# A change to a kernel

A Trainium2 kernel in raw Bass. Each change is traced through the code before it is run; then its result is given, and at the end why.

## The inputs

From the reference program:

~~~python
D_MODEL = 1024
BATCH = 1
SEQ = 1024
DEPTH = 1
MIX_WIDTH = D_MODEL // 2
HG_KEY_DIM = 128
HG_HEADS = MIX_WIDTH // HG_KEY_DIM
HG_VAL_DIM = MIX_WIDTH // HG_HEADS
HG_KEY_WIDTH = HG_HEADS * HG_KEY_DIM
HG_WIDTH = HG_HEADS * HG_VAL_DIM
HG_CHUNK = 64
DIFF_HEAD_DIM = 64
DIFF_HEADS = MIX_WIDTH // (2 * DIFF_HEAD_DIM)
DIFF_QK_WIDTH = DIFF_HEADS * 2 * DIFF_HEAD_DIM
DIFF_V_WIDTH = DIFF_HEADS * 2 * DIFF_HEAD_DIM
Q_BLOCK = 128
IN_WIDTH = 2 * HG_KEY_WIDTH + 2 * HG_WIDTH + 2 * DIFF_QK_WIDTH + 2 * DIFF_V_WIDTH + 2 * D_MODEL
RMS_EPS = 1e-6
kernel_name = "hybrid_hgrn2_diffattn_gated_block"
_drawn_inputs = setup_inputs
def setup_inputs(seed: int = 0) -> dict:
    key = jax.random.key(seed)
    ks = jax.random.split(key, 20)
    f32 = jnp.float32
    n = lambda k, shape, s: jax.random.normal(k, shape, f32) * s
    return {
        "x": n(ks[0], (BATCH, SEQ, D_MODEL), 1.0),
        "c": n(ks[1], (BATCH, D_MODEL), 1.0),
        "w_ada": n(ks[2], (DEPTH, D_MODEL, 3 * D_MODEL), D_MODEL ** -0.5),
        "b_ada": n(ks[3], (DEPTH, 3 * D_MODEL), 0.01),
        "g_pre": 1.0 + n(ks[4], (DEPTH, D_MODEL), 0.02),
        "g_post": 1.0 + n(ks[5], (DEPTH, D_MODEL), 0.02),
        "w_in": n(ks[6], (DEPTH, D_MODEL, IN_WIDTH), D_MODEL ** -0.5),
        "lb_logits": n(ks[7], (DEPTH + 1, HG_KEY_WIDTH), 0.5),
        "hg_norm_gain": 1.0 + n(ks[8], (DEPTH, HG_WIDTH), 0.02),
        "lambda_q1": n(ks[9], (DEPTH, DIFF_HEAD_DIM), 0.1),
        "lambda_k1": n(ks[10], (DEPTH, DIFF_HEAD_DIM), 0.1),
        "lambda_q2": n(ks[11], (DEPTH, DIFF_HEAD_DIM), 0.1),
        "lambda_k2": n(ks[12], (DEPTH, DIFF_HEAD_DIM), 0.1),
        "diff_norm_gain": 1.0 + n(ks[13], (DEPTH, DIFF_V_WIDTH), 0.02),
        "w_branch_a": n(ks[14], (DEPTH, HG_WIDTH, D_MODEL), HG_WIDTH ** -0.5),
        "w_branch_b": n(ks[15], (DEPTH, DIFF_V_WIDTH, D_MODEL), DIFF_V_WIDTH ** -0.5),
        "w_out": n(ks[16], (DEPTH, D_MODEL, D_MODEL), D_MODEL ** -0.5),
    }
def setup_inputs(seed=0):
    import zlib
    import numpy as np
    out = dict(_drawn_inputs(seed))
    spreads = {}
    factors = {'b_ada': 3.826,
     'g_pre': 3.243,
     'g_post': 13.595,
     'hg_norm_gain': 31.342,
     'lambda_q1': 27.691,
     'lambda_k1': 41.558,
     'lambda_k2': 37.352,
     'diff_norm_gain': 38.007,
     'lambda_q2': 8.0}
    for name, (base, spread) in spreads.items():
        noise = np.random.default_rng([zlib.crc32(name.encode()), seed]).standard_normal(out[name].shape)
        drawn = base * np.exp(spread * noise) if base else spread * noise
        out[name] = __import__('jax').numpy.asarray(drawn.astype(out[name].dtype))
    for name, factor in factors.items():
        out[name] = (out[name] * factor).astype(out[name].dtype)
    return out
~~~

## The kernel

This version passes the check below. Parts that the changes do not touch are left out, as marked.

~~~python
from contextlib import ExitStack
import numpy as np
import concourse.bass as bass
from concourse import mybir
ALU = mybir.AluOpType
ACT = mybir.ActivationFunctionType
AX_X = mybir.AxisListType.X
F32 = mybir.dt.float32
F32R = mybir.dt.float32r
I32 = mybir.dt.int32
P = 128
D = 1024
S = 1024
KT = D // P
NT = S // P
HALF = 512
HEADS = 4
MIX = 512
LEVELS = [1, 2, 4, 8, 16, 32, 64]
EPS = 1e-6
LAM_INIT = 0.8 - 0.6 * 1.0
NEG = -1e30
BIG = 2.0 ** 64
DOWN = 2.0 ** -8
UP = 2.0 ** 16
RS = 2.0 ** -12
OVER = P / (RS * 2.0 ** 128)
RS_HALF = 2.0 ** -6
SCRATCH = 1024
BASE = {"q": 0, "f": 512, "i": 1024, "hg": 1536, "dq": 2048, "dk": 2560, "dv": 3072, "dg": 3584,
        "ma": 4096, "mb": 5120}
PAIRS = [("f", "q"), ("i", "hg"), ("dv", "dq"), ("dk", "dg")]
GROUPS = 4 * (HEADS + 2)
PROD = 7
STEPS = GROUPS * PROD
ROUND = 4 * PROD
M1, M2, M6, M5, M7, M3, M4 = range(PROD)
COPIED = (M1, M6, M5, M4)
ADDED = (M2, M7, M3)
def tile_of(g, j):
    r, pair = divmod(g, 4)
    if r < HEADS:
        return PAIRS[pair][j], r
    return ("ma" if r == HEADS else "mb"), 2 * pair + j
def at_product(r, kind_pair, x):
    return PROD * (4 * r + kind_pair) + x
def use(n):
    return n - 6
def slot(v):
    return v % 4 if v < 8 else (v - 8) % 3
def ring_at(v):
    return v - 3 if v < 11 else v - 2
def high_on_act(g):
    return g >= 2
def act_highs(v):
    return v - use(2 * PROD)
def pool_highs(v):
    return v
def act_reads(n):
    return sum((m % PROD) in COPIED for m in range(n + 1))
def dve_reads(n):
    return sum((m % PROD) in ADDED for m in range(2 * PROD, n + 1))
SLOTS = 2 * STEPS
ROUND_SLOTS = 2 * ROUND
ROWS = [7, 6, 5, 4, 3, 2, 1, 0]
QK_AT = [2, 7, 12, 17, 22, 27, 32, 36]
EXP_AT = [4, 9, 14, 19, 24, 29, 34, 37]
COMB_AT = [6, 11, 16, 21, 26, 31, 35, 39]
TR_AT = [(8, 9), (13, 14), (18, 19), (23, 24), (28,), (33,), (37,), (41,)]
PV_AT = [11, 17, 21, 26, 31, 35, 39, 43]
DVT_AT = (0, 3)
SSB_AT = (34, 51)
CLIPB_AT, SQB_AT, OVERB_AT, ROOTB_AT, FINB_AT = (30, 48), (31, 49), (42, 53), (45, 55), (46, 57)
GATEB_AT, MULB_AT = (10, 13), (11, 14)
F_AT = (10, 13)
LEV_AT = [18, 23, 28, 32, 37, 41, 45, 48]
VT_AT, KT_AT, ST_AT, O_AT, SSA_AT = (21, 26), (50, 51), (53, 54), (56, 57), (61, 63)
CLIPA_AT, SQA_AT, OVERA_AT, ROOTA_AT, FINA_AT = (58, 59), (59, 60), (63, 70), (73, 73), (75, 76)
GATEA_AT, MULA_AT = (25, 28), (26, 29)
GATEA_0, MULA_0 = (30, 33), (31, 34)
SUM_HIGH_AT = {16: M6, 20: M5, 24: M7, 28: M4}
SUM_LOW_AT = {17: M6, 21: M5, 33: M7, 38: M4}
ADA_G_AT = [30, 34, 36, 39, 42, 45, 50, 52]
EVICT_AT = {19: (2, 0), 23: (2, 1), 27: (3, 0), 29: (3, 1)}
PIECES = [(0, 2), (2, 4), (4, 8)]
def units(m):
    out = []
    for h in range(HEADS):
        s = m - ROUND_SLOTS * (h + 1)
        for name, at in (("dvt", DVT_AT), ("ssb", SSB_AT)):
            out += [(name, h, z) for z in range(2) if s == at[z]]
        for p, i in enumerate(ROWS):
            if s == PV_AT[p]:
                out.append(("pv", h, i))
            if s == QK_AT[p]:
                out.append(("qk", h, i))
            out += [("tr", h, 2 * i + half) for half, at in enumerate(TR_AT[p]) if s == at]
# ... lines 98 to 104 left out
def attention(m, at):
    return [(h, z) for h in range(HEADS) for z in range(len(at)) if m == ROUND_SLOTS * (h + 1) + at[z]]
def recurrence(m, at, first=None):
    return [(h, z) for h in range(HEADS) for z in range(len(at))
            if m == ROUND_SLOTS * h + (first if first and h == 0 else at)[z]]
ORDER = [u for m in range(SLOTS) for u in units(m)]
AT = {u: n for n, u in enumerate(ORDER)}
BANK_Y = {"ssa": "act", "pv": "act", "kt": "act", "o": "act", "lev": "dve", "st": "dve"}
BANK_X = {"tr": "act", "vt": "act", "dvt": "act", "ssb": "act"}
def row_no(h, i):
    return NT * h + NT - 1 - i
def before(u, names):
    return sum(x[0] in names for x in ORDER[:AT[u]])
def y_act(u):
    return before(u, [k for k, e in BANK_Y.items() if e == "act"])
def y_dve(u):
    return before(u, [k for k, e in BANK_Y.items() if e == "dve"])
def x_act(u):
    return before(u, list(BANK_X))
Y_ALL_ACT = sum(BANK_Y.get(u[0]) == "act" for u in ORDER)
Y_ALL_DVE = sum(BANK_Y.get(u[0]) == "dve" for u in ORDER)
X_ALL = sum(u[0] in BANK_X for u in ORDER)
def tr_count(rows):
    h, p = divmod(rows, NT)
    return 12 * h + p + min(p, 4)
def build(nc, x, c, w_ada, b_ada, g_pre, g_post, w_in, lb_logits, hg_norm_gain, lambda_q1, lambda_k1,
          lambda_q2, lambda_k2, diff_norm_gain, w_branch_a, w_branch_b, w_out, out):
    ctx = ExitStack()
    with ctx:
        BLOCK = 4096
        START = SCRATCH + 128
        def block_at(name, at, n=1, dt=F32, shape=None):
            return nc.alloc_sbuf_tensor_at(name, shape or [P, int(n * 1024)], dt, offset=START + int(at * BLOCK))
# ... lines 138 to 140 left out
        ADA_AT = [[8 + kk / 2 for kk in range(KT)], [12 + kk / 2 for kk in range(KT)],
# ... lines 142 to 160 left out
        f2 = block_at("f2", 41, 0.5)
# ... lines 162 to 169 left out
        p1 = block_at("p1", 49)
# ... lines 171 to 173 left out
        ob = block_at("ob", 53)
        sig = block_at("sig", 54, 0.5)
# ... lines 176 to 179 left out
        Y_AT = [36, 38, 40, 41, 43, 37, 39, 42]
# ... lines 181 to 187 left out
        wb_raw = [block_at(f"wb_raw{z}", 28 + z / 2, 0.5) for z in range(2)]
        wb_hi = [block_at(f"wb_hi{z}", 29 + z / 2, 0.5, F32R) for z in range(2)]
        wb_lo = [block_at(f"wb_lo{z}", 52 + z / 2, 0.5, F32R) for z in range(2)]
        WO_RAW = [24, 25, 26, 27, 12, 13, 14, 15]
        WO_HI = [0, 1, 2, 3, 4, 5, 6, 7]
# ... lines 193 to 200 left out
        def small(name, n, dt=F32):
            t = nc.alloc_sbuf_tensor_at(name, [P, n], dt, offset=small_at[0])
            small_at[0] += 4 * ((n + 7) // 8 * 8)
            return t
        ident = small("ident", P)
        causal = small("causal", P)
        ones = small("ones", P)
# ... lines 208 to 210 left out
        def col(n):
            used[0] += n
            return cols[:, used[0] - n:used[0]]
# ... lines 214 to 216 left out
        VECS = used[0]
# ... lines 218 to 229 left out
        o_dram = [nc.dram_tensor(f"o_kept{b}", [HEADS, P, S], F32).ap() for b in "ab"]
        pj = [ctx.enter_context(nc.psum_tensor(f"pj{n}", [P, HALF], F32)) for n in range(2)]
        sp = ctx.enter_context(nc.psum_tensor("sp", [P, 2, 1024], F32))
        bx = ctx.enter_context(nc.psum_tensor("bx", [P, HALF], F32))
        by = ctx.enter_context(nc.psum_tensor("by", [P, HALF], F32))
        def sem(name):
            return ctx.enter_context(nc.semaphore(name))
# ... lines 237 to 274 left out
        s_gm = sem("s_gm")
        s_ms = sem("s_ms")
        s_unit = {n: sem("s_u_" + n) for n in ("ssa", "pv", "tr", "ssb", "vt", "lev", "kt", "dvt", "st", "o", "br", "qk")}
# ... lines 278 to 285 left out
        s_sqb = sem("s_sqb")
        s_clipa, s_clipb = sem("s_clipa"), sem("s_clipb")
# ... lines 288 to 291 left out
        s_obh = sem("s_obh")
# ... lines 293 to 296 left out
        s_wb = [sem(f"s_wb{z}") for z in range(2)]
        s_wbhi = sem("s_wbhi")
# ... lines 299 to 330 left out
        XT_BANKS = [0, 1, 2, 3, 4, 5, 6, 0, 4, 5, 6, 4, 5, 6, 4, 5]
        xt_bank = [[first_banks[j][th] for th in range(2) for j in range(4)][n] for n in XT_BANKS]
        def part(t, n):
            return t[:, n * HALF:(n + 1) * HALF]
        def home(g, j, half):
            name, n = tile_of(g, j)
            buf = {"f": f, "q": q, "i": stage, "hg": gate_a, "dq": dq, "dk": dk, "dv": stage, "dg": gate_b,
                   "ma": y[n % KT], "mb": sb[n % KT]}[name]
            return part(buf, half)
        def y_free(eng, e):
            eng.wait_ge(s_unit["o"], 2 * HEADS)
            if e == 4:
                eng.wait_ge(s_unit["dvt"], 2 * HEADS)
            elif e == 5:
                eng.wait_ge(s_unit["ssa"], 2 * HEADS)
            elif e in (3, 7):
                eng.wait_ge(s_oah, 2 * HEADS)
        @block.sync
        def _(sp_):
            def load_w(g):
                for m in range(4):
                    j, kh = divmod(m, 2)
                    name, n = tile_of(g, j)
                    base = BASE[name] + P * n
                    sp_.dma_start(w_raw[g % 2][m][:, :].rearrange("p (k n) -> p k n", k=4),
                                  w_in_v[:, 4 * kh:4 * kh + 4, base:base + P]).then_inc(s_wq[g % 2][m], 16)
            def load_wb(m):
                b, mm = divmod(m, KT)
                if m >= 2:
                    sp_.wait_ge(s_wblo, m - 1)
                src = (w_branch_a if b == 0 else w_branch_b)[0].rearrange("(k p) n -> p k n", p=P)
                sp_.dma_start(wb_raw[m % 2][:, :].rearrange("p (k n) -> p k n", k=HEADS),
                              src[:, :, mm * P:(mm + 1) * P]).then_inc(s_wb[m % 2], 16)
            def load_half(g, kh):
                for j in range(2):
                    name, n = tile_of(g, j)
                    base = BASE[name] + P * n
                    sp_.dma_start(w_raw[g][2 * j + kh][:, :].rearrange("p (k n) -> p k n", k=4),
                                  w_in_v[:, 4 * kh:4 * kh + 4, base:base + P]).then_inc(s_wq[g][2 * j + kh], 16)
# ... lines 370 to 438 left out
        N_IDENT = 10 + 1
        N_CONST = 10 + 2 + 6 + 6
        @block.gpsimd
        def _(pool):
            def select(view, pattern, base, mult, fill, op=ALU.is_ge):
                pool.affine_select(out=view, in_=view, compare_op=op, fill=fill, base=base,
                                   pattern=pattern, channel_multiplier=mult).then_inc(s_const, 1)
                done[0] += 1
# ... lines 447 to 459 left out
            def combine(dst, a, b, op):
                if sums[0]:
                    pool.wait_ge(s_wsum, sums[0])
                pool.tensor_tensor(dst[:, :], a[:, :], b[:, :], op).then_inc(s_wsum, 1)
                sums[0] += 1
                pool.wait_ge(s_wsum, sums[0])
            def ring_free(v):
                if v >= 4:
                    pool.wait_ge(s_proj, ring_at(v))
            def high(v, raw):
                pool.tensor_copy(w_hi[slot(v)][:, :], raw[:, :]).then_inc(s_whi, 1)
            def low(v, g, raw):
                if high_on_act(g):
                    pool.wait_ge(s_whj, act_highs(v) + 1)
                else:
                    pool.wait_ge(s_whi, pool_highs(v) + 1)
                pool.tensor_tensor(w_lo[slot(v)][:, :], raw[:, :], w_hi[slot(v)][:, :].bitcast(F32),
                                   ALU.subtract).then_inc(s_wlo, 1)
            def split(v, g, raw):
                if not high_on_act(g):
                    high(v, raw)
                low(v, g, raw)
            def first_sum(g):
                for e in (0, 2):
                    pool.wait_ge(s_wq[g % 2][e], 16 * (g // 2 + 1))
                combine(w_raw[g % 2][2], w_raw[g % 2][0], w_raw[g % 2][2], ALU.subtract)
# ... lines 486 to 523 left out
            def wb_low(m):
                z = m % 2
                if m < 2:
                    pool.wait_ge(s_kept[0], 16 * HEADS)
                pool.wait_ge(s_wbhi, m + 1)
                pool.tensor_tensor(wb_lo[z][:, :], wb_raw[z][:, :], wb_hi[z][:, :].bitcast(F32),
                                   ALU.subtract).then_inc(s_wblo, 1)
            def wo_low(kk):
                pool.wait_ge(s_wohi, kk + 1)
                pool.tensor_tensor(wo_lo[kk][:, :], wo_raw[kk][:, :], wo_hi[kk][:, :].bitcast(F32),
                                   ALU.subtract).then_inc(s_wolo, 1)
# ... lines 535 to 544 left out
        def _(pe):
            def unit(u):
# ... lines 547 to 555 left out
                if name == "qk":
                    i = n
                    pe.wait_ge(s_pja, act_reads(at_product(h, 2, M4)))
                    pe.wait_ge(s_pjd, dve_reads(at_product(h, 3, M3)))
                    w = (i + 1) * P
# ... lines 561 to 591 left out
                elif name == "lev":
                    if n == 0:
                        pe.wait_ge(s_f, 2 * h + 2)
                        pe.wait_ge(s_pja, act_reads(at_product(h, 0, M4)))
                        if h:
                            pe.wait_ge(s_pjd, dve_reads(at_product(h, 0, M7)))
                    else:
                        pe.wait_ge(s_upd, 8 * h + n)
# ... lines 600 to 619 left out
                        cs = slice(cc * P, (cc + 1) * P)
                        last = pe.matmul(by[:, (cc % 4) * P:(cc % 4 + 1) * P], kt[:, cs], v_tok[:, cs], start=True, stop=True)
                elif name == "o":
                    pe.wait_ge(s_yd, y_dve(("st", h, 1)) + 1)
                    for cc in range(4 * n, 4 * n + 4):
                        cs = slice(cc * P, (cc + 1) * P)
                        dst = by[:, (cc % 4) * P:(cc % 4 + 1) * P]
                        last = pe.matmul(dst, v_tok[:, cs], sc[:, cs], start=True, stop=(cc == 0))
                        if cc > 0:
                            last = pe.matmul(dst, st[:, (cc - 1) * P:cc * P], q[:, cs], start=False, stop=True)
                elif name == "ssa":
                    pe.wait_ge(s_sqa, 2 * h + n + 1)
                    last = pe.matmul(by[:, :], ones[:, :], k[:, n * HALF:(n + 1) * HALF], start=True, stop=True)
                elif name == "ssb":
                    pe.wait_ge(s_sqb, 2 * h + n + 1)
                    last = pe.matmul(bx[:, :], ones[:, :], sig[:, :], start=True, stop=True)
                last.then_inc(s_unit[name], 1)
            pe.wait_ge(s_const, N_IDENT)
            pe.wait_ge(s_small, 7 * 16)
            pe.transpose(mod_bank[:, 0:VECS], vec_rows[0:VECS, :], ident[0:VECS, 0:VECS]).then_inc(s_vect, 1)
            def x_block(n):
                half, kk = divmod(n, KT)
                if n == 0:
                    pe.wait_ge(s_xna, 4)
                elif n == KT:
                    pe.wait_ge(s_xnb, 4)
                if n == 7:
                    pe.wait_ge(s_xt, 1)
                elif n >= 8:
                    pe.wait_ge(s_xt, n - 3 if n < 11 else n - 2)
                for t in range(4):
# ... lines 651 to 653 left out
            def mod_columns(p):
                a, b = PIECES[p]
                pe.wait_ge(s_acc, KT * (p + 1))
                if p:
                    pe.wait_ge(s_mod, p)
                for z in range(2):
                    for e in range(a, b):
                        c0 = 2 * P * a + z * P * (b - a) + P * (e - a)
                        last = pe.matmul(mod_bank[:, KT * z + e:KT * z + e + 1], acc[:, c0:c0 + P], ones[:, 0:1],
                                         start=True, stop=True)
                last.then_inc(s_modp, 1)
            def first_product(j, kh, th, kk):
                ks = slice(kk * P, (kk + 1) * P)
                v = 4 * kh + j
                bank, wh, wl = first_banks[j][th], w_hi[slot(v)][:, ks], w_lo[slot(v)][:, ks]
                m = ((M1, M7), (M2, M3))[kh][th]
                first, last = kh == 0 and kk == 0, kh == 1 and kk == 3
                pe.matmul(bank, wh, part(b_hi[m], kk), start=first, stop=False, skip_group_check=True)
                pe.matmul(bank, wh, part(b_lo[m], kk), start=False, stop=False, skip_group_check=True)
                return pe.matmul(bank, wl, part(b_hi[m], kk), start=False, stop=last, skip_group_check=True)
# ... lines 674 to 806 left out
        def _(act):
# ... lines 808 to 812 left out
            def square(t):
                act.wait_ge(s_xl[t], 16)
                if t:
                    act.wait_ge(s_ssx, t)
                act.activation(sq_x[:, :], x_in[:, t * D:(t + 1) * D], ACT.Square,
                               accum_out=ss_x[:, t:t + 1]).then_inc(s_ssx, 1)
            def root(half):
                act.wait_ge(s_rx, half + 1)
                r = r_x[:, 4 * half:4 * half + 4]
                act.activation(r, r, ACT.Sqrt, scale=RS_HALF * RS_HALF).then_inc(s_rsq, 1)
            def scale_x(t):
                x_t = x_in[:, t * D:(t + 1) * D]
                act.activation(x_t, x_t, ACT.Copy, scale=r_x[:, t:t + 1]).then_inc(s_xnb, 1)
            def x_out(n):
                half, kk = divmod(n, KT)
                act.wait_ge(s_xtr, n + 1)
                act.activation(part(xq[kk // 4][half], kk % 4), xt_bank[n], ACT.Copy).then_inc(s_xt, 1)
            HI_OF = ((M1, M7), (M2, M3))
            def affine(e):
                kh, th, kk = e // 8, e // 4 % 2, e % 4
                t = part(xq[kh][th], kk)
                act.wait_ge(s_xt, KT * th + 4 * kh + kk + 1)
                act.activation(t, t, ACT.Identity, scale=mod_s[:, 4 * kh + kk:4 * kh + kk + 1],
                               bias=mod_b[:, 4 * kh + kk:4 * kh + kk + 1]).then_inc(s_b, 1)
            def block_high(e):
                kh, th, kk = e // 8, e // 4 % 2, e % 4
                act.wait_ge(s_b, e + 1)
                act.activation(part(b_hi[HI_OF[kh][th]], kk), part(xq[kh][th], kk), ACT.Copy).then_inc(s_bh, 1)
            def blocks(e0, e1):
                affine(e0)
                for e in range(e0 + 1, e1):
                    affine(e)
                    block_high(e - 1)
                block_high(e1 - 1)
# ... lines 847 to 883 left out
            def first_out(j, th):
                if th:
                    act.wait_ge(s_proj, 5 + j)
                else:
                    act.wait_ge(s_first, j + 1)
                act.activation(part((f, q, stage, gate_a)[j], th), first_banks[j][th], ACT.Copy).then_inc(s_pja, 1)
            def sum_high(m, raw):
                act.activation(b_hi[m][:, :], raw[:, :], ACT.Copy).then_inc(s_bhi[m], 1)
            def event(n):
                g, m = divmod(n, PROD)
# ... lines 894 to 898 left out
                if m == M1:
                    if g > 2:
                        act.wait_ge(s_pjd, dve_reads(n - PROD + M7 - M1))
                    act.activation(snap_a[:, :], bank[:, :], ACT.Copy).then_inc(s_pja, 1)
                elif m == M6:
                    if g > 2:
                        act.wait_ge(s_pjd, dve_reads(n - PROD + M3 - M6))
                    act.activation(snap_b[:, :], bank[:, :], ACT.Copy).then_inc(s_pja, 1)
                elif m == M5:
                    act.wait_ge(s_pjd, dve_reads(n + M2 - M5))
                    act.activation(snap_a[:, :], bank[:, :], ACT.Copy).then_inc(s_pja, 1)
                else:
                    name, e = tile_of(g, 1)
# ... lines 912 to 920 left out
                    elif name == "dg" and r:
                        act.wait_ge(s_obh, 2 * r)
                    elif name == "dg":
                        act.wait_ge(s_t3, 1)
                    elif name == "ma":
                        y_free(act, e)
                    elif name == "mb":
                        act.wait_ge(s_obh, 2 * HEADS)
                    act.activation(dst, bank[:, :], ACT.Sigmoid if name == "mb" else ACT.Copy).then_inc(s_pja, 1)
            gates = [0]
            def gate_sig(gate, half):
                if gates[0]:
                    act.wait_ge(s_gm, gates[0])
                act.activation(sig[:, :], part(gate, half), ACT.Sigmoid).then_inc(s_gs, 1)
                gates[0] += 1
            def forget(r, half):
                if r:
                    act.wait_ge(s_unit["ssa"], 2 * r)
                    act.wait_ge(s_pjd, dve_reads(at_product(r, 0, M3 if half else M2)))
                    act.activation(part(k, half), part(f, half), ACT.Sigmoid, scale=-1.0).then_inc(s_fp, 1)
                    act.activation(part(f, half), part(f, half), ACT.Sigmoid).then_inc(s_fp, 1)
                    act.wait_ge(s_fp, 4 * r + 2 * half)
                else:
                    bank = first_banks[0][half]
                    if half:
                        act.wait_ge(s_proj, 5)
                    else:
                        act.wait_ge(s_first, 1)
                    act.activation(part(k, half), bank, ACT.Sigmoid, scale=-1.0).then_inc(s_fp, 1)
                    act.activation(part(f, half), bank, ACT.Sigmoid).then_inc(s_pja, 1)
                    act.wait_ge(s_fp, half + 1)
                    act.wait_ge(s_pja, 2 * half + 1)
                act.activation(part(k, half), part(k, half), ACT.Copy, scale=one_less_lb[:, r:r + 1])
                act.activation(part(f, half), part(f, half), ACT.Identity, scale=one_less_lb[:, r:r + 1],
                               bias=lb[:, r:r + 1]).then_inc(s_f, 1)
            def merge_gate(g, m, j, half):
                if m == M4:
                    act.wait_ge(s_pja, act_reads(PROD * g + m))
                else:
                    act.wait_ge(s_pjd, dve_reads(PROD * g + m))
                act.activation(home(g, j, half), home(g, j, half), ACT.Sigmoid).then_inc(s_ms, 1)
            def weight_high(n):
# ... lines 963 to 973 left out
                else:
                    act.wait_ge(s_wsum, sums + {M6: 3, M5: 4, M7: 1, M3: 5}[m])
                raw = {M1: a11, M2: a12, M6: w_sum[slot(v)], M5: a11, M7: a21, M3: a12, M4: a22}[m]
                act.activation(w_hi[slot(v)][:, :], raw[:, :], ACT.Copy).then_inc(s_whj, 1)
            def exps(h, i):
                w = (i + 1) * P
                no = row_no(h, i)
                act.wait_ge(s_max, no + 1)
                act.activation(nm[:, 2 * (i % 2):2 * (i % 2) + 2], mx[:, 0:2], ACT.Copy, scale=-0.125).then_inc(s_nm, 1)
                act.wait_ge(s_nm, no + 1)
                for m in range(2):
# ... lines 985 to 989 left out
                    act.activation(dst[:, 0:w], sp[:, m, 0:w], ACT.Exp, bias=nm[:, 2 * (i % 2) + m:2 * (i % 2) + m + 1],
                                   scale=0.125, accum_out=den[:, 2 * (i % 2) + m:2 * (i % 2) + m + 1]).then_inc(s_exp, 1)
            def unit(u):
                name, h, n = u
                if name == "tr":
# ... lines 995 to 997 left out
                    if half == 0 and row_no(h, i) > 0:
                        act.wait_ge(s_unit["pv"], row_no(h, i))
                    act.activation(at[:, half * HALF:half * HALF + w], bx[:, 0:w], ACT.Copy).then_inc(s_xa, 1)
                elif name == "pv":
                    act.wait_ge(s_unit["pv"], row_no(h, n) + 1)
                    if n == ROWS[0] and h:
                        act.wait_ge(s_kept[1], 16 * h)
                    act.activation(ob[:, n * P:(n + 1) * P], by[:, 0:P], ACT.Copy).then_inc(s_ya, 1)
                elif name == "vt":
                    act.wait_ge(s_unit["vt"], 2 * h + n + 1)
                    act.activation(part(v_tok, n), bx[:, :], ACT.Copy).then_inc(s_xa, 1)
                elif name == "dvt":
                    act.wait_ge(s_unit["dvt"], 2 * h + n + 1)
                    if h == 0:
                        act.wait_ge(s_t3, 1)
                    act.activation(part(va_tok, n), bx[:, :], ACT.Copy).then_inc(s_xa, 1)
                elif name == "kt":
                    act.wait_ge(s_unit["kt"], 2 * h + n + 1)
                    act.activation(part(kt, n), by[:, :], ACT.Copy).then_inc(s_ya, 1)
                elif name == "o":
                    act.wait_ge(s_unit["o"], 2 * h + n + 1)
                    if n == 0 and h:
                        act.wait_ge(s_kept[0], 16 * h)
                    act.activation(part(oa, n), by[:, :], ACT.Copy).then_inc(s_ya, 1)
                elif name == "ssa":
                    act.wait_ge(s_unit["ssa"], 2 * h + n + 1)
                    act.activation(part(rms, n), by[:, :], ACT.Copy, scale=UP * RS / P, bias=EPS * RS).then_inc(s_ya, 1)
                elif name == "ssb":
                    act.wait_ge(s_unit["ssb"], 2 * h + n + 1)
                    act.activation(sig[:, :], bx[:, :], ACT.Copy, scale=UP * RS / P, bias=EPS * RS).then_inc(s_xa, 1)
            def o_high(b):
                act.wait_ge(s_or[b], 16 * HEADS)
                act.wait_ge(s_proj, use(STEPS - PROD + (M2 if b == 0 else M7)) + 1)
                for h in range(HEADS):
                    act.activation(o_hi[b][:, h * S:(h + 1) * S], o_raw[b][h][:, :], ACT.Copy).then_inc(s_ohi[b], 1)
            forget(0, 0)
            first_out(1, 0)
            forget(0, 1)
            first_out(1, 1)
            for m in range(2 * PROD, SLOTS + 2):
                n, z = divmod(m, 2)
                for h, e in attention(m, ROOTB_AT):
                    act.wait_ge(s_rvb, 2 * h + e + 1)
                    act.activation(sig[:, :], sig[:, :], ACT.Sqrt).then_inc(s_rtb, 1)
                if m in EVICT_AT:
                    first_out(*EVICT_AT[m])
                if z == 0 and n > 2 * PROD:
                    event(n - 1)
                if z == 0 and 2 * PROD <= n + 2 < STEPS and high_on_act((n + 2) // PROD):
                    weight_high(n + 2)
                if m < SLOTS:
                    for u in units(m):
                        unit(u)
                for h, e in recurrence(m, GATEA_AT, GATEA_0):
# ... lines 1052 to 1054 left out
                    elif e == 0:
                        act.wait_ge(s_pjd, dve_reads(at_product(h, 1, M7)))
                        gate_sig(gate_a, 1)
                    else:
                        act.wait_ge(s_pja, act_reads(at_product(h, 1, M4)))
                        gate_sig(gate_a, 0)
                for h, e in attention(m, GATEB_AT):
                    if h and e == 0:
                        act.wait_ge(s_obh, 2 * h)
                    if e == 0:
                        act.wait_ge(s_pjd, dve_reads(at_product(h, 3, M7)))
                        gate_sig(gate_b, 1)
                    else:
                        act.wait_ge(s_pja, act_reads(at_product(h, 3, M4)))
                        gate_sig(gate_b, 0)
                for h, e in recurrence(m, F_AT):
                    forget(h, e)
                g, x = divmod(n, PROD)
                if z == 1 and x == 0 and g > 4 * (HEADS + 1):
                    for p, j, half in ((M2, 0, 0), (M7, 1, 1), (M3, 0, 1)):
                        merge_gate(g - 1, p, j, half)
                if z == 1 and x in (1, 2, 3, 4) and 4 * (HEADS + 1) <= g < GROUPS:
                    merge_gate(g - 4, *((M2, 0, 0), (M4, 1, 0), (M7, 1, 1), (M3, 0, 1))[x - 1])
                for h, p in attention(m, EXP_AT):
                    exps(h, ROWS[p])
                for h, e in recurrence(m, SQA_AT):
                    act.wait_ge(s_clipa, 2 * h + e + 1)
                    act.activation(part(k, e), part(k, e), ACT.Square, scale=DOWN).then_inc(s_sqa, 1)
                for h, e in recurrence(m, ROOTA_AT):
                    act.wait_ge(s_rva, 2 * h + e + 1)
                    act.activation(part(rms, e), part(rms, e), ACT.Sqrt).then_inc(s_rta, 1)
                for h, e in attention(m, SQB_AT):
                    act.wait_ge(s_clipb, 2 * h + e + 1)
                    act.activation(sig[:, :], sig[:, :], ACT.Square, scale=DOWN).then_inc(s_sqb, 1)
                if m in SUM_HIGH_AT:
                    e = SUM_HIGH_AT[m]
                    if e == M6:
                        act.wait_ge(s_t2, 4)
                    elif e == M5:
                        act.wait_ge(s_t1, 4)
                    elif e == M7:
                        act.wait_ge(s_t3, 1)
                    else:
                        act.wait_ge(s_t4, 1)
                    sum_high(e, b_raw[e])
                if m == 59:
                    act.wait_ge(s_lamd, 1)
                    act.activation(lam_exp, lam_sum, ACT.Exp).then_inc(s_lame, 1)
                if m == 2 * (STEPS - PROD + M2 + 3):
                    o_high(0)
                if m == 2 * (STEPS - PROD + M7 + 2):
                    o_high(1)
            def wb_high(m):
                z = m % 2
                act.wait_ge(s_wb[z], 16 * (m // 2 + 1))
                if m >= 2:
                    act.wait_ge(s_unit["br"], 2 * (m - 1))
                act.activation(wb_hi[z][:, :], wb_raw[z][:, :], ACT.Copy).then_inc(s_wbhi, 1)
            wb_high(0)
            wb_high(1)
            def wo_high(kk):
                act.wait_ge(s_wo[kk], 16)
                if kk == 4:
                    act.wait_ge(s_unit["br"], 16)
                act.activation(wo_hi[kk][:, :], wo_raw[kk][:, :], ACT.Copy).then_inc(s_wohi, 1)
            for n in range(4 * KT):
                if n % 2 == 0 and 2 <= n < 4 * KT - 2:
                    wb_high(n // 2 + 1)
                if n in (2, 4, 6, 8):
                    if n == 2:
                        act.wait_ge(s_olo[0], HEADS)
                    wo_high(n // 2 - 1)
                if n in (18, 20, 22, 24):
                    wo_high(4 + (n - 18) // 2)
                if n == 18:
                    act.wait_ge(s_gb, 1)
                    act.activation(gp_row[:, 0:HALF], pj[0][:, :], ACT.Copy)
                    act.activation(gp_row[:, HALF:D], pj[1][:, :], ACT.Copy).then_inc(s_gpr, 1)
                if n >= 16 and n % 2 == 1:
                    m = (n - 16) // 2
                    act.wait_ge(s_ysum, 2 * (m + 1))
                    act.activation(y_hi[m][:, :], y[m][:, :], ACT.Copy).then_inc(s_yhi, 1)
            def root_o(t):
                act.wait_ge(s_ro, t + 1)
                act.activation(r_o[:, t:t + 1], r_o[:, t:t + 1], ACT.Sqrt, scale=RS_HALF * RS_HALF).then_inc(s_rsqo, 1)
            for t in range(NT - 1):
                act.wait_ge(s_y2, t + 1)
                if t:
                    act.wait_ge(s_y2s, t)
                act.activation(sq_o[:, :], sp[:, t % 2, :], ACT.Square, accum_out=ss_o[:, t:t + 1]).then_inc(s_y2s, 1)
                root_o(t)
            for n in range(2):
# ... lines 1147 to 1152 left out
        def _(dve):
            seq = [0]
            def then(ins):
                seq[0] += 1
                ins.then_inc(s_dv, 1)
                dve.wait_ge(s_dv, seq[0])
# ... lines 1159 to 1166 left out
            def norm(half):
                dve.wait_ge(s_ssx, 4 * half + 4)
                ts = slice(4 * half, 4 * half + 4)
                then(dve.tensor_scalar(ss_x[:, ts], ss_x[:, ts], RS / D, EPS * RS, ALU.mult, ALU.add))
                dve.reciprocal(r_x[:, ts], ss_x[:, ts]).then_inc(s_rx, 1)
            def scale_x(t):
                x_t = x_in[:, t * D:(t + 1) * D]
                dve.tensor_scalar(x_t, x_t, r_x[:, t:t + 1], None, ALU.mult).then_inc(s_xna, 1)
            def add_ada(p, kk):
                a, b = PIECES[p]
                part_acc = acc[:, 2 * P * a:2 * P * b]
                if kk % 2 == 0:
                    dve.wait_ge(s_ada[p % 2][kk // 2], 64 if p == 2 else 32)
                if kk == 0:
                    dve.tensor_scalar(part_acc, ada[p][kk][:, :], c_silu[:, 0:1], None, ALU.mult).then_inc(s_acc, 1)
                else:
                    dve.wait_ge(s_acc, KT * p + kk)
                    dve.scalar_tensor_tensor(out=part_acc, in0=ada[p][kk][:, :], scalar=c_silu[:, kk:kk + 1], in1=part_acc,
                                             op0=ALU.mult, op1=ALU.add).then_inc(s_acc, 1)
            def mod_piece(p):
                a, b = PIECES[p]
                dve.wait_ge(s_modp, p + 1)
                psum = mod_bank[:, 0:2 * KT].rearrange("p (z e) -> p z e", z=2)
                then(dve.tensor_tensor(mod_both[:, :, a:b], psum[:, :, a:b], b_both[:, :, a:b], ALU.add))
                dve.scalar_tensor_tensor(out=mod_s[:, a:b], in0=mod_1[:, a:b], scalar=1.0, in1=pre_col[:, a:b], op0=ALU.add,
                                         op1=ALU.mult).then_inc(s_mod, 1)
            LO_OF = ((M1, M7), (M2, M3))
            def block_low(e):
                kh, th, kk = e // 8, e // 4 % 2, e % 4
                m = LO_OF[kh][th]
                dve.wait_ge(s_bh, e + 1)
                dve.tensor_tensor(part(b_lo[m], kk), part(xq[kh][th], kk), part(b_hi[m], kk).bitcast(F32),
                                  ALU.subtract).then_inc(s_bl, 1)
# ... lines 1200 to 1234 left out
            for kk in range(4):
                dve.tensor_tensor(part(b_raw[M5], kk), part(xq[0][1], kk), part(xq[0][0], kk), ALU.subtract).then_inc(s_t1, 1)
                block_low(8 + kk)
            dve.wait_ge(s_t1, 4)
            for kk in range(4):
                block_low(12 + kk)
            for kk in range(4):
                dve.tensor_tensor(part(b_raw[M6], kk), part(xq[1][1], kk), part(b_raw[M5], kk), ALU.subtract).then_inc(s_t2, 1)
            dve.wait_ge(s_t2, 4)
            dve.tensor_tensor(b_raw[M4][:, :], xq[1][0][:, :], b_raw[M6][:, :], ALU.subtract).then_inc(s_t4, 1)
            dve.wait_ge(s_proj, 4)
            dve.tensor_tensor(b_raw[M7][:, :], xq[1][1][:, :], xq[0][1][:, :], ALU.subtract).then_inc(s_t3, 1)
            def sum_low(m, raw):
                dve.wait_ge(s_bhi[m], 1)
                dve.tensor_tensor(b_lo[m][:, :], raw[:, :], b_hi[m][:, :].bitcast(F32), ALU.subtract).then_inc(s_blo[m], 1)
# ... lines 1250 to 1252 left out
            def event(n):
# ... lines 1254 to 1266 left out
                elif name == "i":
                    dve.wait_ge(s_blo[M6], 1)
                elif name == "dv":
                    dve.wait_ge(s_unit["vt"], 2 * (r + 1))
# ... lines 1271 to 1278 left out
                elif name == "dg" and r:
                    dve.wait_ge(s_obh, 2 * (r - 1) + 1)
                elif name == "dg":
                    dve.wait_ge(s_t3, 1)
                elif name == "ma":
                    y_free(dve, e)
                elif name == "mb":
                    dve.wait_ge(s_obh, 2 * HEADS)
                dve.wait_ge(s_proj, use(n) + 1)
                dve.wait_ge(s_pja, act_reads({M2: n - 1, M7: n - 1, M3: n - 3}[m]))
                dve.tensor_tensor(home(g, j, half), pj[n % 2][:, :], snap[:, :], ALU.add).then_inc(s_pjd, 1)
            gates = [0]
            def gate_mul(gate, half):
                gates[0] += 1
                dve.wait_ge(s_gs, gates[0])
                dve.tensor_tensor(part(gate, half), part(gate, half), sig[:, :], ALU.mult).then_inc(s_gm, 1)
            fs = {1: f[:, :], 2: f2[:, :], 4: f[:, 0:256], 8: f[:, 256:384], 16: f[:, 384:448], 32: f[:, 448:480],
                  64: f64_, 128: f128_}
            def update(g):
                pairs = fs[g].rearrange("p (b s) -> p b s", s=2)
                qv = q[:, :].rearrange("p (b s j) -> p b s j", s=2, j=g)[:, :, 1, :]
                kv = k[:, :].rearrange("p (b s j) -> p b s j", s=2, j=g)[:, :, 0, :]
                shape = [P, 512 // g, g]
                dve.tensor_tensor(qv, qv, pairs[:, :, 0:1].to_broadcast(shape), ALU.mult)
                dve.tensor_tensor(kv, kv, pairs[:, :, 1:2].to_broadcast(shape), ALU.mult).then_inc(s_upd, 1)
            def unit(u):
# ... lines 1305 to 1335 left out
                            ins = dve.tensor_copy(dst, by[0:64, :].rearrange("p (c j) -> p c j", c=NT))
                        else:
                            for z in range(2):
                                zp = slice(64 * z, 64 * z + 64)
                                dst = sc[zp, :].rearrange("p (c y b s j) -> p c y b s j", c=NT, y=2, s=2, j=g)[:, :, z, :, 1, :]
                                mask = masks[n - 1][zp, 32 * z:32 * z + 32].bitcast(I32).rearrange("p (a b j) -> p a b j", a=1, j=g)
                                src = by[zp, 0:NT * 32].rearrange("p (c b j) -> p c b j", c=NT, j=g)
                                ins = dve.copy_predicated(dst, mask.to_broadcast([64, NT, 32 // g, g]), src)
                        ins.then_inc(s_yd, 1)
                        pairs = fs[g].rearrange("p (b s) -> p b s", s=2)
                        then(dve.tensor_tensor(fs[2 * g], pairs[:, :, 0], pairs[:, :, 1], ALU.mult))
                elif name == "st":
                    dve.wait_ge(s_unit["st"], 2 * h + n + 1)
                    if n == 0:
                        dve.wait_ge(s_upd, 8 * h + 8)
                    else:
                        dve.wait_ge(s_yd, y_dve(("st", h, 0)) + 1)
                    for cc in range(4 * n, min(4 * n + 4, NT - 1)):
                        dst, src = st[:, cc * P:(cc + 1) * P], by[:, (cc % 4) * P:(cc % 4 + 1) * P]
                        if cc == 0:
                            ins = dve.tensor_copy(dst, src)
                        else:
                            ins = dve.scalar_tensor_tensor(out=dst, in0=st[:, (cc - 1) * P:cc * P], scalar=f128_[:, cc:cc + 1],
                                                           in1=src, op0=ALU.mult, op1=ALU.add)
                        if cc == min(4 * n + 3, NT - 2):
                            ins.then_inc(s_yd, 1)
                        else:
                            then(ins)
            def clip_a(h, n):
                dve.wait_ge(s_ya, y_act(("o", h, n)) + 1)
                dve.tensor_scalar(part(k, n), part(oa, n), BIG, -BIG, ALU.min, ALU.max).then_inc(s_clipa, 1)
            def clip_b(h, e):
                dve.wait_ge(s_ya, y_act(("pv", h, 0 if e else 4)) + 1)
                dve.wait_ge(s_gm, gates[0])
                if h or e:
                    dve.wait_ge(s_obh, 2 * h + e)
                dve.tensor_scalar(sig[:, :], part(ob, 1 - e), BIG, -BIG, ALU.min, ALU.max).then_inc(s_clipb, 1)
            def over(buf, done):
                then(dve.reciprocal(buf, buf))
                dve.scalar_tensor_tensor(out=buf, in0=buf, scalar=OVER, in1=buf, op0=ALU.is_gt, op1=ALU.mult).then_inc(done, 1)
            def combine(h, i):
                w, pair = (i + 1) * P, 2 * (i % 2)
                dve.wait_ge(s_exp, 2 * row_no(h, i) + 2)
                then(dve.reciprocal(rden[:, 0:2], den[:, pair:pair + 2]))
                then(dve.tensor_scalar(p1[:, 0:w], p1[:, 0:w], rden[:, 1:2], neg_lam, ALU.mult, ALU.mult))
                dve.scalar_tensor_tensor(out=p0[i % 2][:, 0:w], in0=p0[i % 2][:, 0:w], scalar=rden[:, 0:1], in1=p1[:, 0:w],
                                         op0=ALU.mult, op1=ALU.add).then_inc(s_comb, 1)
            def finish(o, root, gain, gate, done):
                then(dve.tensor_tensor(o, o, root, ALU.mult))
                dve.scalar_tensor_tensor(out=o, in0=o, scalar=gain, in1=gate, op0=ALU.mult, op1=ALU.mult).then_inc(done, 1)
            def o_low(b):
                for h in range(HEADS):
                    dve.wait_ge(s_ohi[b], h + 1)
                    if h == 0:
                        dve.wait_ge(s_proj, use(STEPS - PROD + (M6 if b == 0 else M3)) + 1)
                    cut = slice(h * S, (h + 1) * S)
                    dve.tensor_tensor(o_lo[b][:, cut], o_raw[b][h][:, :], o_hi[b][:, cut].bitcast(F32),
                                      ALU.subtract).then_inc(s_olo[b], 1)
            for m in range(2 * PROD, SLOTS + 2):
# ... lines 1395 to 1420 left out
                for h, e in attention(m, OVERB_AT):
                    dve.wait_ge(s_xa, x_act(("ssb", h, e)) + 1)
                    over(sig[:, :], s_rvb)
                if m in ADA_G_AT:
# ... lines 1425 to 1451 left out
            def y_low(m):
                dve.wait_ge(s_yhi, m + 1)
                dve.tensor_tensor(y_lo[m][:, :], y[m][:, :], y_hi[m][:, :].bitcast(F32),
                                  ALU.subtract).then_inc(s_ylo, 1)
            for n in range(4 * KT):
# ... lines 1457 to 1460 left out
                elif n == 2 * KT:
                    dve.wait_ge(s_ms, 28)
                    dve.wait_ge(s_pja, act_reads(STEPS - 1))
                dve.wait_ge(s_unit["br"], n + 1)
                bank = br_banks[n % 4]
                if b == 0:
# ... lines 1467 to 1474 left out
            def norm_o(t):
                if t == NT - 1:
                    dve.wait_ge(s_y2s, NT + 1)
                    then(dve.tensor_tensor(ss_o[:, t:t + 1], ss_o[:, t:t + 1], t_o, ALU.add))
                else:
                    dve.wait_ge(s_y2s, t + 1)
                then(dve.tensor_scalar(ss_o[:, t:t + 1], ss_o[:, t:t + 1], RS / D, EPS * RS, ALU.mult, ALU.add))
                dve.reciprocal(r_o[:, t:t + 1], ss_o[:, t:t + 1]).then_inc(s_ro, 1)
                dve.wait_ge(s_rsqo, t + 1)
# ... lines 1484 to 1503 left out
_INS = ["x", "c", "w_ada", "b_ada", "g_pre", "g_post", "w_in", "lb_logits", "hg_norm_gain", "lambda_q1", "lambda_k1",
        "lambda_q2", "lambda_k2", "diff_norm_gain", "w_branch_a", "w_branch_b", "w_out"]
def kernel(**inputs):
# ... lines 1507 to 1510 left out
    for name in _INS:
        a = np.ascontiguousarray(inputs[name])
        arrays[f"in_{name}"] = a
        args.append(nc.dram_tensor(f"in_{name}", a.shape, mybir.dt.from_np(a.dtype), kind="ExternalInput").ap())
    out = nc.dram_tensor("out_x", inputs["x"].shape, F32, kind="ExternalOutput").ap()
# ... lines 1516 to 1519 left out
~~~

## The check

Each version is built for the chip and then run in the instruction-level simulator with its race detector on. The run must end, and the outputs must be finite and agree with the reference within bounds. A version can fail by a data race, a semaphore race, a deadlock, NaN or inf, wrong values, a read of memory that it has not written, or a refusal by the build. The simulator fills memory that was never written with NaN and refuses most reads of bytes that still belong to an earlier tile.

## Change 1, to the kernel above

~~~diff
--- before.py
+++ after.py
@@ -67,10 +67,10 @@
 EXP_AT = [4, 9, 14, 19, 24, 29, 34, 37]
 COMB_AT = [6, 11, 16, 21, 26, 31, 35, 39]
 TR_AT = [(8, 9), (13, 14), (18, 19), (23, 24), (28,), (33,), (37,), (41,)]
-PV_AT = [11, 17, 21, 26, 31, 35, 39, 43]
+PV_AT = [11, 16, 21, 26, 30, 35, 39, 43]
 DVT_AT = (0, 3)
-SSB_AT = (34, 51)
-CLIPB_AT, SQB_AT, OVERB_AT, ROOTB_AT, FINB_AT = (30, 48), (31, 49), (42, 53), (45, 55), (46, 57)
+SSB_AT = (34, 48)
+CLIPB_AT, SQB_AT, OVERB_AT, ROOTB_AT, FINB_AT = (30, 45), (31, 46), (42, 50), (45, 53), (46, 54)
 GATEB_AT, MULB_AT = (10, 13), (11, 14)
 F_AT = (10, 13)
 LEV_AT = [18, 23, 28, 32, 37, 41, 45, 48]
@@ -79,7 +79,7 @@
 GATEA_AT, MULA_AT = (25, 28), (26, 29)
 GATEA_0, MULA_0 = (30, 33), (31, 34)
 SUM_HIGH_AT = {16: M6, 20: M5, 24: M7, 28: M4}
-SUM_LOW_AT = {17: M6, 21: M5, 33: M7, 38: M4}
+SUM_LOW_AT = {17: M6, 21: M5, 32: M7, 36: M4}
 ADA_G_AT = [30, 34, 36, 39, 42, 45, 50, 52]
 EVICT_AT = {19: (2, 0), 23: (2, 1), 27: (3, 0), 29: (3, 1)}
 PIECES = [(0, 2), (2, 4), (4, 8)]
@@ -632,7 +632,7 @@
                     last = pe.matmul(by[:, :], ones[:, :], k[:, n * HALF:(n + 1) * HALF], start=True, stop=True)
                 elif name == "ssb":
                     pe.wait_ge(s_sqb, 2 * h + n + 1)
-                    last = pe.matmul(bx[:, :], ones[:, :], sig[:, :], start=True, stop=True)
+                    last = pe.matmul(bx[:, :], ones[:, :], (sig, p1)[n][:, 0:HALF], start=True, stop=True)
                 last.then_inc(s_unit[name], 1)
             pe.wait_ge(s_const, N_IDENT)
             pe.wait_ge(s_small, 7 * 16)
@@ -1024,12 +1024,20 @@
                     act.activation(part(rms, n), by[:, :], ACT.Copy, scale=UP * RS / P, bias=EPS * RS).then_inc(s_ya, 1)
                 elif name == "ssb":
                     act.wait_ge(s_unit["ssb"], 2 * h + n + 1)
+                    if n:
+                        act.wait_ge(s_obh, 2 * h + 1)
                     act.activation(sig[:, :], bx[:, :], ACT.Copy, scale=UP * RS / P, bias=EPS * RS).then_inc(s_xa, 1)
             def o_high(b):
                 act.wait_ge(s_or[b], 16 * HEADS)
                 act.wait_ge(s_proj, use(STEPS - PROD + (M2 if b == 0 else M7)) + 1)
                 for h in range(HEADS):
                     act.activation(o_hi[b][:, h * S:(h + 1) * S], o_raw[b][h][:, :], ACT.Copy).then_inc(s_ohi[b], 1)
+            def wb_high(m):
+                z = m % 2
+                act.wait_ge(s_wb[z], 16 * (m // 2 + 1))
+                if m >= 2:
+                    act.wait_ge(s_unit["br"], 2 * (m - 1))
+                act.activation(wb_hi[z][:, :], wb_raw[z][:, :], ACT.Copy).then_inc(s_wbhi, 1)
             forget(0, 0)
             first_out(1, 0)
             forget(0, 1)
@@ -1085,7 +1093,8 @@
                     act.activation(part(rms, e), part(rms, e), ACT.Sqrt).then_inc(s_rta, 1)
                 for h, e in attention(m, SQB_AT):
                     act.wait_ge(s_clipb, 2 * h + e + 1)
-                    act.activation(sig[:, :], sig[:, :], ACT.Square, scale=DOWN).then_inc(s_sqb, 1)
+                    t = (sig, p1)[e][:, 0:HALF]
+                    act.activation(t, t, ACT.Square, scale=DOWN).then_inc(s_sqb, 1)
                 if m in SUM_HIGH_AT:
                     e = SUM_HIGH_AT[m]
                     if e == M6:
@@ -1104,14 +1113,8 @@
                     o_high(0)
                 if m == 2 * (STEPS - PROD + M7 + 2):
                     o_high(1)
-            def wb_high(m):
-                z = m % 2
-                act.wait_ge(s_wb[z], 16 * (m // 2 + 1))
-                if m >= 2:
-                    act.wait_ge(s_unit["br"], 2 * (m - 1))
-                act.activation(wb_hi[z][:, :], wb_raw[z][:, :], ACT.Copy).then_inc(s_wbhi, 1)
-            wb_high(0)
-            wb_high(1)
+                if m in (SLOTS - 4, SLOTS - 2):
+                    wb_high((m - SLOTS + 4) // 2)
             def wo_high(kk):
                 act.wait_ge(s_wo[kk], 16)
                 if kk == 4:
@@ -1366,10 +1369,11 @@
                 dve.tensor_scalar(part(k, n), part(oa, n), BIG, -BIG, ALU.min, ALU.max).then_inc(s_clipa, 1)
             def clip_b(h, e):
                 dve.wait_ge(s_ya, y_act(("pv", h, 0 if e else 4)) + 1)
-                dve.wait_ge(s_gm, gates[0])
-                if h or e:
-                    dve.wait_ge(s_obh, 2 * h + e)
-                dve.tensor_scalar(sig[:, :], part(ob, 1 - e), BIG, -BIG, ALU.min, ALU.max).then_inc(s_clipb, 1)
+                if e == 0:
+                    dve.wait_ge(s_gm, gates[0])
+                if e == 0 and h:
+                    dve.wait_ge(s_obh, 2 * h)
+                dve.tensor_scalar((sig, p1)[e][:, 0:HALF], part(ob, 1 - e), BIG, -BIG, ALU.min, ALU.max).then_inc(s_clipb, 1)
             def over(buf, done):
                 then(dve.reciprocal(buf, buf))
                 dve.scalar_tensor_tensor(out=buf, in0=buf, scalar=OVER, in1=buf, op0=ALU.is_gt, op1=ALU.mult).then_inc(done, 1)
~~~

### Trace

1. The hunks, in order.
- `PV_AT`: row 6 moves from slot 17 to 16, row 3 from 31 to 30 (bank `by`, and `ob`).
- `SSB_AT`, `CLIPB_AT`, `SQB_AT`, `OVERB_AT`, `ROOTB_AT`, `FINB_AT`: half e=1 moves to 48, 45, 46, 50, 53, 54 (`sig`, `ob`, `bx`).
- `SUM_LOW_AT`: M7 from 33 to 32, M4 from 38 to 36 (`b_lo`).
- PE `ssb`: for n=1 the moving operand is `p1[:, 0:512]`.
- ACT `ssb`: for n=1 an added wait `s_obh >= 2h+1`. `wb_high` is defined earlier.
- ACT square: for e=1 in place on `p1`.
- `wb_high(0)` and `wb_high(1)` are called at m=332 and 334 (`SLOTS`=336) and no longer after the loop (`wb_raw`, `wb_hi`, `s_wb`, `s_wbhi`).
- `clip_b`: e=1 writes `p1`, and its `s_gm` and `s_obh` waits go.

2. `PV_AT`. Does a row's PV still come after its transposes? Row 6 has COMB 11, TR (13, 14), PV 16. Row 3 has COMB 26, TR 28, PV 30. The bank counts `y_act`, `y_dve` and `x_act` are computed from `ORDER`, which is rebuilt from the new tables, and the ACT waits `row_no(h, n) + 1` keep the row order. In `by`, PV 16 comes ahead of lev 18, and PV 30 falls between lev 28 and lev 32. PE's own bank waits are left out, but the counts they can call follow the order.

3. Does `clip_b` e=0 still see its rows? It waits `y_act(("pv", h, 4)) + 1`, row 4 at slot 26, and clips `part(ob, 1)`, rows 4 to 7. Clip is at 30, where row 3 is now also evicted, but row 3 writes columns 384 to 511, in the other half. e=1 waits on row 0, PV 43, and clips at 45. Both halves are complete when read.

4. Who else holds `p1` at slot 45? `combine` reads and writes `p1[:, 0:w]`; the last, row 0, is at 39. Clip e=1 waits for the eviction of PV row 0, which needs the transposed row from that `combine`, signalled by `s_comb`. So the last DVE read has completed, not merely issued. ACT's exponentials finished before it, since `combine` waits `s_exp >= 2 * row_no + 2`. The write covers all 512 columns, so the square reads only fresh bytes. `p1` is a one-block F32 tile, 1024 columns; the slice fits.

5. From `p1` onward: clip increments `s_clipb` to 2h+2, ACT waits for it and squares in place, `s_sqb` reaches 2h+2, PE waits for that and reads `p1`. Could the next head's `exps`, at 56+4, overwrite `p1` while PE reads? ACT's `ssb` n=1 unit at 48 waits `s_unit["ssb"] >= 2h+2`, attached to that matmul, and comes earlier in the ACT stream than the next `exps`. PE's read is over. Head 3 has no successor among the `exps`.

6. Can `sig` be overwritten while half 0 uses it? Half 0: clip 30, square 31, `ssb` 34, over 42, root 45, finish 46. Half 1 first touches `sig` at ACT 48, after `s_obh >= 2h+1`, which the second instruction of finish e=0 raises. Its first instruction is followed by a wait through `then`, so the root read is complete. The removed `s_obh` wait in clip is replaced by this one, and clip e=1 no longer touches `sig`.

7. The removed `s_gm` wait for e=1: are gates in `sig` between 30 and 54? `GATEB_AT` is 10, 13 and `GATEA_AT` 25, 28; `GATEA_0` at 30, 33 applies to round 0, before attention starts at 56. The next gate write is at 66, where ACT waits `s_obh >= 2h`. No gate lies in the interval.

8. Is there a cycle through the new wait? ACT 48 waits for DVE finish at 46, which needs root e=0 at ACT 45. PE `ssb` at 48 needs ACT square 46, which needs DVE clip 45, which needs ACT PV 43. Every edge points to an earlier slot. After it, over at 50 waits `x_act(("ssb", h, 1)) + 1`, root 53 and finish 54 follow. On DVE, clip 45 precedes finish 46 but needs nothing from it.

9. `gate_b` with the new times: DVE's `dg` M7 event for r waits `s_obh >= 2r-1`, ACT's M4 event `s_obh >= 2r`. Finish e=1 now comes at 54, earlier than 57, ahead of the ACT event at 56. That relaxes the wait.

10. `SUM_LOW_AT`. `sum_low` waits `s_bhi[m] >= 1`, and the highs are at 24 and 28, before 32 and 36. Could M7's low still be needed by the first products? `first_product` ends each step with `wl` against `b_hi`, after the `b_lo` matmul; the high's overwrite at 24 already needs those reads over. For M4, its address and any neighbour sharing it are in left-out lines, as is its order against the ada step also at 36. Not decidable; no printed line shows a conflict.

11. `wb_high` at 332 and 334. `wb_hi` lies on block 29. Does a late product read it? Its former tenant's address is left out. `WO_HI`, `WO_RAW` and the waits of `o_high` fit moving-side sums below block 28 and weight pieces above, but this is inference. ACT passed event 164 (M5 of group 23) at m=330, so product 164 is finished, and even groups' raw pieces, used up by product 160, would be free.

12. Can the earlier `s_wb` wait hang? `load_wb` has no inner wait for m<2; the calls in SP are left out. Only a load gated on ACT's last events, 167 for instance, would close a cycle, and none is printed. `s_wb[z]` counts 16 per load, and `wb_high(2)` still follows in the later loop, so the `s_wbhi` order is unchanged.

13. Operands: DVE `tensor_scalar`, ACT Square and matmul on SBUF F32 slices, all the same kinds as `sig`. PE reads 512 columns into one bank.

14. Weighing: the printed paths close. The riskiest new access is `p1` as scratch, closed by the PV row 0 wait before it and `s_unit["ssb"]` after it. The residue is the unprinted tenant and load time behind `wb_high`, and M4's low. The forecast is a pass.

Verdict before the run: it passes the check (chance of passing: 80 in 100).

### Result

The version passed the check. It also gave the right result on a Trainium2 chip.

## Why change 1 passed

A near version read memory that it had not written, or went out of bounds:

~~~text
RuntimeError: Attempt to read data for sbuf tensor y3_154 (id: 111) accessed memory that's potentially conflicting with
  - f2_128 (line 137, 
~~~

From that version to this one:

~~~diff
--- before.py
+++ after.py
@@ -633,5 +633,5 @@
                 elif name == "ssb":
                     pe.wait_ge(s_sqb, 2 * h + n + 1)
-                    last = pe.matmul(bx[:, :], ones[:, :], (sig, f2)[n][:, :], start=True, stop=True)
+                    last = pe.matmul(bx[:, :], ones[:, :], (sig, p1)[n][:, 0:HALF], start=True, stop=True)
                 last.then_inc(s_unit[name], 1)
             pe.wait_ge(s_const, N_IDENT)
@@ -1094,6 +1094,6 @@
                 for h, e in attention(m, SQB_AT):
                     act.wait_ge(s_clipb, 2 * h + e + 1)
-                    t = (sig, f2)[e]
-                    act.activation(t[:, :], t[:, :], ACT.Square, scale=DOWN).then_inc(s_sqb, 1)
+                    t = (sig, p1)[e][:, 0:HALF]
+                    act.activation(t, t, ACT.Square, scale=DOWN).then_inc(s_sqb, 1)
                 if m in SUM_HIGH_AT:
                     e = SUM_HIGH_AT[m]
@@ -1352,6 +1352,4 @@
                     if n == 0:
                         dve.wait_ge(s_upd, 8 * h + 8)
-                        if h:
-                            dve.wait_ge(s_unit["ssb"], 2 * h)
                     else:
                         dve.wait_ge(s_yd, y_dve(("st", h, 0)) + 1)
@@ -1376,5 +1374,5 @@
                 if e == 0 and h:
                     dve.wait_ge(s_obh, 2 * h)
-                dve.tensor_scalar((sig, f2)[e][:, :], part(ob, 1 - e), BIG, -BIG, ALU.min, ALU.max).then_inc(s_clipb, 1)
+                dve.tensor_scalar((sig, p1)[e][:, 0:HALF], part(ob, 1 - e), BIG, -BIG, ALU.min, ALU.max).then_inc(s_clipb, 1)
             def over(buf, done):
                 then(dve.reciprocal(buf, buf))
~~~

The easiest place to break was the scratch for half 1 of `clip_b` in the last head. `CLIPB_AT` puts that write at slot 4*56+45 = 269, when merge tiles already occupy reused memory. The line that keeps it right is `dve.tensor_scalar((sig, p1)[e][:, 0:HALF], ...)`.

The near version wrote `(sig, f2)[e]`. `f2` starts at block 41, half a block long. `Y_AT` gives `y[3]` block 41 too, so `f2` covers its half 0. ACT's `M4` event of group 17 (product 125) fills that half at m=252. `y_free` waits on `s_oah` for tile 3, not on `s_clipb` or `s_sqb`. The clip at 269 and the in-place square at 270 then overwrite it. The message names a read of `y3` conflicting with `f2`; the reader is likely `merge_gate(17, M4, 1, 0)` at m=299, which the message does not name.

`p1` is at block 49, outside `Y_AT`. Row 0's PV follows the last `combine`, and the clip waits for that PV. ACT's `ssb` waits for PE's read before the next head's `exps`. The addresses of `sb` are left out, but "mb" writes wait `s_obh` for `2 * HEADS`, after these uses. The rule comes from the code's addresses and the message.

The trace in hindsight. The forecast was right. Steps 4 and 5 decided it: the last `combine` and the PV wait close `p1` before the clip, and `s_unit["ssb"]` closes it before the next `exps`. Neither asked which merge tile might share the scratch's bytes in the last head, the point that the near version's failure turns on; block 49 is not in `Y_AT`, and "mb" writes wait for `s_obh`.



Steps 10, 11 and 12 rested on left-out lines, and step 11 on inference about block 29. The pass settles for this program that M4's earlier low, the former tenant of `wb_hi` and the load behind `s_wb` cause no failure.

To carry over. When a change borrows an existing buffer as scratch, compute which later tiles share its offset and run the last head by slot number: ordering against the buffer's own users does not protect a tile already written over the same bytes.
